# A change to a kernel

A Trainium2 kernel in raw Bass. Each change is traced through the code before it is run; then its result is given, and at the end why.

## The inputs

From the reference program:

~~~python
D_MODEL = 2048
BATCH = 1
SEQ = 256
DEPTH = 1
DEC_BATCH = 8
DEC_SEQ = 8
PAST_LEN = 2048
PAGE_SIZE = 128
NORM_EPS = 1e-6
RWKV_HEAD_DIM = 64
RWKV_WIDTH = D_MODEL // 2
RWKV_HEADS = RWKV_WIDTH // RWKV_HEAD_DIM
W_LORA = 96
A_LORA = 96
G_LORA = 256
RWKV_PROJ = 3 * RWKV_WIDTH + W_LORA + A_LORA + G_LORA
RWKV_GN_EPS = 64e-5
V_DIM = 128
MLA_WIDTH = D_MODEL - RWKV_WIDTH
MLA_HEADS = MLA_WIDTH // V_DIM
Q_LORA = 512
KV_LORA = 256
NOPE_DIM = 128
ROPE_DIM = 64
ROPE_THETA = 10000.0
MLA_SCALE = (NOPE_DIM + ROPE_DIM) ** -0.5
Q_BLOCK = 128
IN_PROJ = RWKV_PROJ + Q_LORA + KV_LORA + ROPE_DIM
MIX_WIDTH = RWKV_WIDTH + MLA_WIDTH
MEM_TOKENS = 256
MEM_HEADS = 4
MEM_HEAD_DIM = 128
MEM_WIDTH = MEM_HEADS * MEM_HEAD_DIM
MEM_SCALE = MEM_HEAD_DIM ** -0.5
N_GROUPS = 4
EXPERTS_PER_GROUP = 8
N_EXPERTS = N_GROUPS * EXPERTS_PER_GROUP
TOP_K = 2
EXPERT_FF = 512
MOE_BLOCK = 128
kernel_name = "hymba_rwkv7_mla_hmoe_step"
F32 = jnp.float32
~~~

The reference program's inputs, by name, type and shape:

~~~text
x_prompt: float32 [1, 256, 2048]
x_sample: float32 [8, 8, 2048]
mem_prompt: float32 [1, 256, 2048]
cache_kv_latent: float32 [1, 160, 128, 256]
cache_k_rope: float32 [1, 160, 128, 64]
cache_mem_k: float32 [1, 8, 256, 4, 128]
cache_mem_v: float32 [1, 8, 256, 4, 128]
state_rwkv: float32 [1, 8, 16, 64, 64]
state_rwkv_shift: float32 [1, 8, 3520]
page_table: int32 [8, 16]
ln_mix_g: float32 [1, 2048]
w_in: float32 [1, 2048, 4352]
rwkv_mu: float32 [1, 3520]
rwkv_w0: float32 [1, 1024]
rwkv_w_w2: float32 [1, 96, 1024]
rwkv_a0: float32 [1, 1024]
rwkv_w_a2: float32 [1, 96, 1024]
rwkv_w_g2: float32 [1, 256, 1024]
rwkv_k_k: float32 [1, 1024]
rwkv_k_a: float32 [1, 1024]
rwkv_r_k: float32 [1, 16, 64]
rwkv_gn_g: float32 [1, 1024]
rwkv_gn_b: float32 [1, 1024]
mla_q_norm_g: float32 [1, 512]
mla_w_qb: float32 [1, 512, 1536]
mla_kv_norm_g: float32 [1, 256]
mla_w_kvb: float32 [1, 256, 2048]
w_out: float32 [1, 2048, 2048]
ln_mem_g: float32 [1, 2048]
mem_norm_g: float32 [1, 2048]
w_mq: float32 [1, 2048, 512]
w_mk: float32 [1, 2048, 512]
w_mv: float32 [1, 2048, 512]
w_mo: float32 [1, 512, 2048]
ln_moe_g: float32 [1, 2048]
w_router_c: float32 [1, 2048, 4]
b_router_c: float32 [1, 4]
w_router_f: float32 [1, 2048, 32]
b_router_f: float32 [1, 32]
w_gate: float32 [1, 32, 2048, 512]
w_up: float32 [1, 32, 2048, 512]
w_down: float32 [1, 32, 512, 2048]
final_norm_g: float32 [2048]
~~~

## The kernel

This version passes the check below. Parts that the changes do not touch are left out, as marked.

~~~python
import math
from contextlib import ExitStack
import concourse.bass as bass
import numpy as np
from concourse import mybir
F32 = mybir.dt.float32
I32 = mybir.dt.int32
ALU = mybir.AluOpType
ACT = mybir.ActivationFunctionType
AX = mybir.AxisListType
D = 2048
DT = D // 128
# ... lines 13 to 113 left out
def load_front(nc, d, S):
    with ExitStack() as ctx:
        sb = lambda n, s, t=F32: ctx.enter_context(nc.sbuf_tensor(n, s, t))
        ps = lambda n, s=(128, 512): ctx.enter_context(nc.psum_tensor(n, list(s), F32))
# ... lines 118 to 267 left out
def project_in(nc, d, S, outs):
    total = len(IN_TILES)
    MIXED = [s for s, (t, _, _) in enumerate(IN_TILES) if t < 28]
    with ExitStack() as ctx:
        sem = lambda n: S.semaphore(nc, "in_" + n)
        sb = lambda n, s, t=F32: ctx.enter_context(nc.sbuf_tensor(n, s, t))
        ps = lambda n: ctx.enter_context(nc.psum_tensor(n, [128, 512], F32))
# ... lines 275 to 534 left out
    both = lambda m, q, e: [((m, q, h), e) for h in range(2)]
# ... lines 536 to 578 left out
        S.arena = sb("rw_arena", [128, sum(w for _, w in names)])
        S.at_X, S.at_solve = at["X"], at["solve"]
# ... lines 581 to 607 left out
        S.nn = flat("X", 0, 4096).rearrange("p (c j n) -> p c j n", c=NCH, j=HP)
        assert at["epos"] == at["cum"] + FULL and HP * 336 >= 2560 and at["tmp"] == at["bb"] + FULL and FULL + 1536 == 4096
        S.y = y = S.al
# ... lines 611 to 616 left out
        bank = [ctx.enter_context(nc.psum_tensor(f"hb{i}", [128, 512], F32)) for i in range(8)]
# ... lines 618 to 1234 left out
def mla_project(nc, d, S, outs):
    with ExitStack() as ctx:
        sb = lambda n, s, t=F32: ctx.enter_context(nc.sbuf_tensor(n, s, t))
        ps = lambda n, s=(128, 512): ctx.enter_context(nc.psum_tensor(n, list(s), F32))
# ... lines 1239 to 1245 left out
        bank = [ps(f"p_proj{i}") for i in range(4)]; p_rot = [ps("p_rot0"), ps("p_rot1")]; p_tok = [ps("p_tok0"), ps("p_tok1")]
# ... lines 1247 to 1440 left out
def mla_prompt(nc, d, S):
    with ExitStack() as ctx:
        sb = lambda n, s, t=F32: ctx.enter_context(nc.sbuf_tensor(n, s, t))
        ps = lambda n, s=(128, 1024): ctx.enter_context(nc.psum_tensor(n, list(s), F32))
        sem = lambda n: S.semaphore(nc, n)
        score = sb("score_p", [128, 2, 4, SEQ]); prob = sb("prob_p", [128, 2, 4, SEQ]); probT = sb("probT_p", [128, 4, 2, 128])
# ... lines 1447 to 1449 left out
        turned = sem("p_turned"); ta = sem("p_turn_a"); made = sem("p_made"); ov = sem("p_out_v")
        GROUPS = [(i, q) for i in range(2) for q in range(2)]
        q_own = sb("q_of_samples", [128, 2, NB * 64]); qp_own = sb("qp_of_samples", [64, NB * 64]); q_apart = sem("q_of_samples_made"); q_spread = sem("q_spread")
        with nc.Block() as block:
# ... lines 1454 to 1467 left out
            def _(pool):
# ... lines 1469 to 1472 left out
                for b in range(NBUF - 1):
                    gather_pages(pool, d, S, b, last_row)
            @block.tensor
            def _(pe):
# ... lines 1477 to 1489 left out
                for g, (i, q) in enumerate(GROUPS):
# ... lines 1491 to 1501 left out
                    for x in range(4):
                        if x % 2 == 0:
                            pe.wait_ge(ta, 2 * g + x // 2 + 1)
                        for ci in range(2):
                            for b in range(i + 1):
                                ins = pe.matmul(p_o[:, 512 * ci + 128 * x:512 * ci + 128 * x + 128], S.c_tok[:, b, 128 * ci:128 * ci + 128], probT[:, x, b, :], start=(b == 0), stop=(b == i))
# ... lines 1508 to 1531 left out
                    for c in parts:
                        if c == 0:
                            dve.wait_ge(S.lat_in[0], 16)
                        if c == 8:
                            dve.wait_ge(S.rope_in[0], 16)
                        turn_key_block(dve, S, 0, c, first_keys(S, c)).then_inc(S.key_turned, 1)
                def keep_out(g):
                    i, q = GROUPS[g]
                    dve.wait_ge(made, g + 1)
                    dve.tensor_copy(S.o_lat[:, :, 4 * q:4 * q + 4, 128 * i:128 * i + 128], p_o[:, :].rearrange("p (c x n) -> p c x n", c=2, x=4)).then_inc(ov, 1)
                largest(0)
                normalize(0)
                for g in range(4):
                    if g == 1:
                        turn_first_keys(range(0, 5))
                    if g == 2:
                        turn_first_keys(range(5, NCB))
                    if g < 3:
                        largest(g + 1)
                        normalize(g + 1)
                    keep_out(g)
            @block.scalar
            def _(act):
                def exponentials(g):
                    w = 128 * (GROUPS[g][0] + 1)
                    act.wait_ge(bias, g + 1)
                    if g >= 2:
                        act.wait_ge(turned, g - 1)
                    for x in range(4):
                        act.activation(prob[:, g % 2, x, 0:w], score[:, g % 2, x, 0:w], ACT.Exp, bias=stat[:, 1, g, x:x + 1], scale=MLA_SCALE,
                                       accum_out=stat[:, 2, g, x:x + 1]).then_inc(exped, 1)
                exponentials(0)
                for g, (i, q) in enumerate(GROUPS):
                    act.wait_ge(turned, g + 1)
                    if g >= 1:
                        act.wait_ge(made, g)
                    for u in range(2):
                        act.copy(probT[:, 2 * u:2 * u + 2, 0:i + 1, :], p_t[:, 512 * u:512 * u + 512].rearrange("p (x b n) -> p x b n", x=2, b=2)[:, :, 0:i + 1, :]).then_inc(ta, 1)
                    if g < 3:
                        exponentials(g + 1)
NBUF = 3
NCB = (KVL + ROPE) // 32
def page_buffers(nc, S, sb):
    S.lat = [sb(f"lat{i}", [128, NPG, KVL]) for i in range(NBUF)]; S.rope = [sb(f"rope{i}", [128, NPG, ROPE]) for i in range(NBUF)]
    S.key_turned = S.semaphore(nc, "k_turned")
    S.lat_in = [S.semaphore(nc, f"lat_in{i}") for i in range(NBUF)]; S.rope_in = [S.semaphore(nc, f"rope_in{i}") for i in range(NBUF)]
def first_keys(S, c):
    home, at = (S.lat[NBUF - 1], 512 * c) if c < 8 else (S.rope[NBUF - 1], 512 * (c - 8))
    return home[:, :, :].rearrange("p k n -> p (k n)")[:, at:at + 512]
def turn_key_block(dve, S, b, c, dst):
    src = S.lat[b % NBUF][:, :, 32 * c:32 * c + 32] if c < 8 else S.rope[b % NBUF][:, :, 32 * (c - 8):32 * (c - 8) + 32]
    return dve.transpose(dst.rearrange("p (k n) -> p k n", n=32), src)
def gather_pages(pool, d, S, b, last_row):
    for cache, dst, signal in ((d['cache_kv_latent'][0], S.lat, S.lat_in), (d['cache_k_rope'][0], S.rope, S.rope_in)):
        pool.indirect_dma_start(out=dst[b % NBUF][:, :, :].rearrange("p k n -> p (k n)"), out_offset=None, in_=cache.rearrange("i (r k) n -> (i r) (k n)", r=8),
                                in_offset=bass.IndirectOffsetOnAxis(ap=S.page_rows[:, b:b + 1], axis=0), bounds_check=last_row, oob_is_err=False).then_inc(signal[b % NBUF], 16)
def mla_sample(nc, d, S):
    with ExitStack() as ctx:
        sb = lambda n, s, t=F32: ctx.enter_context(nc.sbuf_tensor(n, s, t))
        ps = lambda n, s=(128, 512): ctx.enter_context(nc.psum_tensor(n, list(s), F32))
        sem = lambda n: S.semaphore(nc, n)
        lat = S.lat
        kT = sb("k_blocks", [128, NCB, NPG * 32])
        prob = sb("prob_s", [128, 8, 4, 32]); probT = S.probT_s
        new = sb("new_scores", [64, 64]); p_new = sb("p_new", [64, 64]); p_newT = sb("p_newT", [64, 64])
        stat = sb("stat_s", [128, 2, 10]); o_rows = sb("o_rows", [128, KVL])
        qs = sb("q_of_sample", [128, 2, MH, ND]); qps = sb("qp_of_sample", [64, MH, ND]); q_ready = sem("sq_ready")
        score_banks = ps("ps_s", (128, 2048))[:, :].rearrange("p (a n) -> p a n", a=4); p_s, p_n = score_banks[:, :, 0:256], score_banks[0:64, 0, 256:320]
        p_pt = ps("ps_pt", (128, 1024)); p_r = ps("ps_r"); p_o = ps("ps_o")
        key_turned = S.key_turned; key_used = sem("k_used"); scored = sem("s_scored"); chain = sem("s_chain"); bias = sem("s_bias")
        exped = sem("s_exped"); p_turned = sem("s_p_turned"); p_copied = sem("s_p_copied"); new_copied = sem("s_new_copied"); made = sem("s_made"); inverted = sem("s_inverted"); rows = sem("s_rows"); o_turned = sem("s_o_turned"); stored = sem("s_kept")
        with nc.Block() as block:
            @block.sync
            def _(sp):
                sp.wait_ge(scored, NB)
                sp.dma_start(S.raw_out, d['w_out'][0].rearrange("(t p) n -> p t n", p=128)[:, :, 0:128]).then_inc(S.raw_out_in[0], 16)
            @block.gpsimd
            def _(pool):
                last_row = pool.to_reg(NPHYS * 8 - 1)
                for b in range(NBUF - 1, NB):
# ... lines 1612 to 1617 stand in the diff
            def _(pe):
                def past(b, parts):
                    for c in parts:
                        pe.wait_ge(key_turned, NCB * b + c + 1)
                        if c == 0 and b:
                            pe.wait_ge(exped, b)
                        keys = kT[:, c, :] if b else first_keys(S, c)
                        for half in range(2):
                            for a in range(4):
                                quad = slice(32 * a, 32 * a + 32)
                                ins = pe.matmul(p_s[64 * half:64 * half + 64, a, :], S.q_parts[c][quad, 64 * b:64 * b + 64], keys[quad, 256 * half:256 * half + 256], start=(c == 0), stop=(c == NCB - 1))
                        ins.then_inc(key_used, 1)
                def new_keys(b):
                    pe.wait_ge(q_ready, b + 1)
                    for ci in range(2):
                        pe.matmul(p_n, qs[:, ci, :, :].rearrange("p h t -> p (h t)"), S.c[:, ci, SEQ:T], start=(ci == 0), stop=False)
                    pe.matmul(p_n, qps[:, :, :].rearrange("p h t -> p (h t)"), S.kp[:, SEQ:T], start=False, stop=True).then_inc(scored, 1)
                def turn_rows(b):
                    pe.wait_ge(rows, b + 1)
                    if b:
                        pe.wait_ge(stored, b)
                    for ci in range(2):
                        ins = pe.matmul(p_r[:, 64 * ci:64 * ci + 64], o_rows[:, 128 * ci:128 * ci + 128], S.table("eye2"), start=True, stop=True)
                    ins.then_inc(o_turned, 1)
                def turn_probabilities(b):
                    pe.wait_ge(exped, b + 1)
                    if b:
# ... lines 1645 to 1660 stand in the diff
                        ch = slice(128 * half, 128 * half + 128)
                        ins = pe.matmul(p_o[64 * half:64 * half + 64, ch], p_newT[:, :], S.c_tok[0:64, 2, ch], start=False, stop=True)
                    ins.then_inc(made, 1)
                for b in range(NB):
                    past(b, range(NCB))
                    new_keys(b)
                    if b >= 2:
                        turn_rows(b - 2)
                    if b:
                        turn_probabilities(b - 1)
                        values(b - 1)
                turn_probabilities(NB - 1)
                turn_rows(NB - 2)
                values(NB - 1)
                turn_rows(NB - 1)
            @block.vector
            def _(dve):
                done = [0]
                def step(ins):
                    done[0] += 1
                    ins.then_inc(chain, 1)
                    dve.wait_ge(chain, done[0])
                def turn_keys(b, parts):
                    for c in parts:
                        if c == 0:
                            dve.wait_ge(S.lat_in[b % NBUF], 16 * (b // NBUF + 1))
                        if c == 8:
                            dve.wait_ge(S.rope_in[b % NBUF], 16 * (b // NBUF + 1))
                        if b >= 2:
                            dve.wait_ge(key_used, NCB * (b - 1) + c + 1)
                        turn_key_block(dve, S, b, c, kT[:, c, :]).then_inc(key_turned, 1)
                def largest(b):
                    st = lambda k, half=0: stat[64 * half:64 * half + 64, b % 2, k:k + 1]
                    dve.wait_ge(scored, b + 1)
                    dve.tensor_reduce(stat[:, b % 2, 0:1], p_s, AX.XY, ALU.max)
                    step(dve.tensor_tensor(new[:, :], p_n, S.table("own_causal")[0:64, 64 * b:64 * b + 64], ALU.add))
                    dve.tensor_copy(st(1), st(0, 1))
                    step(dve.tensor_reduce(st(2), new[:, :], AX.X, ALU.max))
                    step(dve.scalar_tensor_tensor(st(3), st(0), st(1), st(2), ALU.max, ALU.max))
                    dve.tensor_scalar(st(4), st(3), -MLA_SCALE, None, ALU.mult)
                    dve.tensor_scalar(st(4, 1), st(3), -MLA_SCALE, None, ALU.mult).then_inc(bias, 1)
                def sums(b):
                    st = lambda k, half=0: stat[64 * half:64 * half + 64, b % 2, k:k + 1]
                    dve.wait_ge(exped, b + 1)
                    step(dve.tensor_copy(st(7), st(5, 1)))
                    step(dve.scalar_tensor_tensor(st(8), st(5), st(7), st(6), ALU.add, ALU.add))
                    step(dve.reciprocal(st(9), st(8)))
                    dve.tensor_copy(st(9, 1), st(9)).then_inc(inverted, 1)
                def store(b):
                    dve.wait_ge(o_turned, b + 1)
                    dve.tensor_copy(S.o_lat[:, :, :, SEQ + ND * b:SEQ + ND * b + ND], p_r[:, 0:128].rearrange("p (c h t) -> p c h t", c=2, h=MH)).then_inc(stored, 1)
                turn_keys(1, range(0, 6))
                largest(0)
                turn_keys(1, range(6, NCB))
                for b in range(1, NB):
                    sums(b - 1)
                    largest(b)
                    if b >= 2:
                        store(b - 2)
                    if b + 1 < NB:
                        turn_keys(b + 1, range(NCB))
                sums(NB - 1)
                store(NB - 2)
                store(NB - 1)
            @block.scalar
            def _(act):
                def queries(b):
                    if b:
                        act.wait_ge(scored, b)
                    act.copy(qs[:, :, :, :].rearrange("p c h t -> p (c h) t"), S.q_lat[:, :, :, SEQ + ND * b:SEQ + ND * b + ND].rearrange("p c h t -> p (c h) t"))
                    act.copy(qps[:, :, :], S.q_pe[:, :, SEQ + ND * b:SEQ + ND * b + ND]).then_inc(q_ready, 1)
# ... lines 1732 to 1746 stand in the diff
                    act.activation(o_rows[:, :], p_o[:, 0:KVL], ACT.Copy, scale=stat[:, b % 2, 9:10]).then_inc(rows, 1)
                queries(0)
                for b in range(NB):
                    if b >= 2:
                        scale_rows(b - 2)
                    if b:
                        copies(b - 1)
                    exponentials(b)
                    if b + 1 < NB:
                        queries(b + 1)
                scale_rows(NB - 2)
                copies(NB - 1)
                scale_rows(NB - 1)
def memory_weights(d, c):
    if c < 8:
        return d[('w_mk', 'w_mv')[c // 4]][0].rearrange("(t p) n -> p t n", p=128)[:, 4 * (c % 4):4 * (c % 4) + 4, :]
    return d['w_mq'][0].rearrange("(t p) n -> p t n", p=128)[:, :, 128 * (c - 8):128 * (c - 8) + 128]
def weight_view(raw, c):
    return raw.rearrange("p (t n) -> p t n", t=4 if c < 8 else DT)
def heads_out(nc, d, S):
    w = d['w_out'][0].rearrange("(t p) n -> p t n", p=128)
    with ExitStack() as ctx:
        sem = lambda n: S.semaphore(nc, "ho_" + n)
        sb = lambda n, s, t=F32: ctx.enter_context(nc.sbuf_tensor("ho_" + n, s, t))
        ps = lambda n: ctx.enter_context(nc.psum_tensor("ho_" + n, [128, 512], F32))
        raw = [S.raw_out] + [sb(f"raw{i}", [128, DT, 128])[:, :, :] for i in range(3)]
        xh, xl = sb("x_high", [128, DT, T], FR), sb("x_low", [128, DT, T], FR)
        wh = [sb(f"w_high{i}", [128, DT, 128], FR) for i in range(2)]; wl = [sb(f"w_low{i}", [128, DT, 128], FR) for i in range(2)]
        p_uv = [ps(f"uv{i}") for i in range(4)]; acc = [ps(f"acc{i}") for i in range(4)]
        uv_made = sem("uv_made"); x_high = sem("x_high"); x_low = sem("x_low"); w_high = sem("w_high"); w_low = sem("w_low"); done = sem("done"); added = sem("added")
        xT_in = sem("xT_in")
        with nc.Block() as block:
            @block.sync
            def _(sp):
                def load(k):
                    sp.dma_start(raw[k % 4], w[:, :, 128 * k:128 * k + 128]).then_inc(S.raw_out_in[k % 4], 16)
                for k in range(1, 4):
                    load(k)
                sp.wait_ge(uv_made, MH)
                sp.dma_start(S.xT[:, :, :].rearrange("p t n -> p (t n)"), S.xT_dram).then_inc(xT_in, 16)
                sp.wait_ge(w_low, 1)
                load(4)
                sp.dma_start(S.mem_tokens, d['mem_prompt'][0].rearrange("(i p) n -> p i n", p=128)).then_inc(S.mem_in, 16)
                sp.dma_start(weight_view(S.spare_late[0], 0), memory_weights(d, 0)).then_inc(S.mem_w_in[0], 16)
                for k in range(5, DT):
                    sp.wait_ge(w_low, k - 3)
                    load(k)
                sp.wait_ge(w_low, 13)
                sp.dma_start(weight_view(S.spare_late[1], 1), memory_weights(d, 1)).then_inc(S.mem_w_in[1], 16)
            @block.tensor
            def _(pe):
                for h in range(MH):
                    if h >= 4:
                        pe.wait_ge(x_low, 8 + h - 3)
                    for ci in range(2):
                        ins = pe.matmul(p_uv[h % 4][:, 0:T], S.w_kvb[:, ci, 256 * h + 128:256 * h + 256], S.o_lat[:, ci, h, :], start=(ci == 0), stop=(ci == 1))
                    ins.then_inc(uv_made, 1)
                for k in range(DT):
                    pe.wait_ge(w_high, k + 1)
                    if k >= 4:
                        pe.wait_ge(added, k - 3)
                    o = acc[k % 4][:, 0:T]
                    for t in range(DT):
                        if k == 0:
                            pe.wait_ge(x_high, t + 1)
                        pe.matmul(o, wh[k % 2][:, t, :], xh[:, t, :], start=(t == 0), stop=False)
                    if k == 0:
                        pe.wait_ge(x_low, DT)
                    for t in range(DT):
                        pe.matmul(o, wh[k % 2][:, t, :], xl[:, t, :], start=False, stop=False)
                    pe.wait_ge(w_low, k + 1)
                    for t in range(DT):
                        ins = pe.matmul(o, wl[k % 2][:, t, :], xh[:, t, :], start=False, stop=(t == DT - 1))
                    ins.then_inc(done, 1)
            @block.scalar
            def _(act):
                def split(k):
                    act.wait_ge(S.raw_out_in[k % 4], 16 * (k // 4 + 1))
                    if k >= 2:
                        act.wait_ge(done, k - 1)
# ... lines 1827 to 1868 left out
        bank = [ctx.enter_context(nc.psum_tensor(f"mi_bank{i}", [128, 512], F32)) for i in range(8)]
# ... lines 1870 to 2050 left out
def memory_attend(nc, d, S):
    with ExitStack() as ctx:
        sb = lambda n, s, t=F32: ctx.enter_context(nc.sbuf_tensor(n, s, t))
        ps = lambda n, s=(128, 1024): ctx.enter_context(nc.psum_tensor(n, list(s), F32))
        sem = lambda n: S.semaphore(nc, n)
        free_low = S.low_row[:, MEMH * MEM + 2 * 512 + MEMH * T:MEMH * MEM + 2 * 512 + MEMH * T + 2 * MEMH * MEM]
        prob = free_low.rearrange("p (i h n) -> p i h n", i=2, h=MEMH); probT = sb("probT_m", [128, MEMH, 2, 128]); stat = sb("stat_m", [128, 4, 2, MEMH])
# ... lines 2058 to 2062 left out
        S.wmo_in = [sem(f"wmo_in{i}") for i in range(4)]
# ... lines 2064 to 2068 left out
        with nc.Block() as block:
# ... lines 2070 to 2083 left out
            def _(pe):
# ... lines 2085 to 2095 left out
                def prompt_out(i):
                    pe.wait_ge(kept, i + 1)
                    for h in range(MEMH):
                        for b in range(2):
                            ins = pe.matmul(p_b[1][:, 512 * i + 128 * h:512 * i + 128 * h + 128], S.mem_v[:, b, 128 * h:128 * h + 128], probT[:, h, b, :], start=(b == 0), stop=(b == 1))
# ... lines 2101 to 2190 left out
            def _(act):
                def keep_turned(i):
# ... lines 2193 to 2195 left out
                    act.copy(probT[:, :, :, :].rearrange("p h b n -> p (h b n)"), p_b[0][:, :]).then_inc(kept, 1)
# ... lines 2197 to 2220 left out
    before = sum(n for _, _, n in S.still_parts[g][:k])
# ... lines 2222 to 2228 left out
def memory_out_and_route(nc, d, S):
    T = S.T
    with ExitStack() as ctx:
        sb = lambda n, s, t=F32: ctx.enter_context(nc.sbuf_tensor(n, s, t))
        ps = lambda n, s=(128, 512): ctx.enter_context(nc.psum_tensor(n, list(s), F32))
# ... lines 2234 to 2250 left out
        before = S.tables_sb[:, TABLE_W - 128:TABLE_W]
# ... lines 2252 to 2490 left out
def experts(nc, d, S, outs, ident):
    with ExitStack() as ctx:
        sb = lambda n, s, t=F32: ctx.enter_context(nc.sbuf_tensor(n, s, t))
        ps = lambda n, s=(128, 512): ctx.enter_context(nc.psum_tensor(n, list(s), F32))
# ... lines 2495 to 2831 left out
        S = Shared()
        S.T = T
        S.x2_dram = nc.dram_tensor("x2_dram", [T, D], F32).ap()
        S.xT_dram = nc.dram_tensor("xT_dram", [128, DT * T], F32).ap()
        S.tables_sb = sb("tables_sb", [128, TABLE_W]); S.vectors = sb("vectors", [128, 256]); S.eps = sb("eps", [128, 1])
        S.ident = S.table("ident")
        S.slot_of = sb("slot_of", [128, 2 * SL]); S.no_row = sb("no_row", [128, 1]); S.row_base = sb("row_base", [128, 1]); S.row_of = sb("row_of", [128, 3, NE, 4])
        S.pos_of = sb("pos_of", [128, 3, NE + 1]); S.most = sb("most", [128, 1], I32); S.shift = sb("shift", [128, 1])
        S.shifted = sem("shifted"); S.w_in = [sem(f"w_in_e{g}") for g in range(6)]
# ... lines 2841 to 2848 left out
        S.qa, S.kv, S.kr, S.k, S.sg, S.st_out = part(128, 4, T), part(128, 2, T), part(64, T), part(128, 8, T), part(128, 2, T), part(128, 512)
        at[0] = 0
        S.mem_kT, S.mem_v, S.mem_q = part(128, MEMH, MEM), part(128, 2, 512), part(128, MEMH, T)
        S.mem_o = S.tables_sb[:, TABLE_AT["centre"][0]:TABLE_AT["centre"][0] + MEMH * T].rearrange("p (h n) -> p h n", h=MEMH)
        S.o_lat = low[:, 0:2 * MH * T].rearrange("p (c h n) -> p c h n", c=2, h=MH)
        S.probT_s = low[:, 2 * MH * T:2 * MH * T + 1024].rearrange("p (j n) -> p j n", j=8)
        S.h3 = low[:, :].rearrange("p (i t q) -> p i t q", i=3, t=DT)
# ... lines 2856 to 2932 left out
~~~

## The check

Each version is built for the chip and then run in the instruction-level simulator with its race detector on. The run must end, and the outputs must be finite and agree with the reference within bounds. A version can fail by a data race, a semaphore race, a deadlock, NaN or inf, wrong values, a read of memory that it has not written, or a refusal by the build. The simulator fills memory that was never written with NaN and refuses most reads of bytes that still belong to an earlier tile. The race detector takes semaphore waits and drains, with what follows from them, as order. Queue order serves between TensorE's matmuls and transposes, except in the row-tile case below; on another engine it does not order a compute instruction's write after an earlier compute instruction's read, whatever the distance. It also counts as data races, when nothing orders them, two engines on one PSUM bank and 32-partition quadrant, reads included; two matmuls from different row tiles of one tiling mode into one bank and quadrant; and two Pool instructions in which different Q7 cores both read or both write the same 16 partitions, the cores being counted from each operand's start partition. A wait on an engine's compute instruction covers its earlier compute instructions. Most reads of SBUF or PSUM bytes last written under another tensor's name are refused, padding included.

## Change 1, to the kernel above

~~~diff
--- before.py
+++ after.py
@@ -1612,6 +1612,7 @@
                     if b < NBUF:
                         pool.wait_ge(key_used, NCB)
                     else:
+                        pool.wait_ge(new_copied, b - NBUF + 2)
                         pool.wait_ge(made, b - NBUF + 1)
                     gather_pages(pool, d, S, b, last_row)
             @block.tensor
@@ -1645,16 +1646,16 @@
                         pe.wait_ge(rows, b)
                     pe.transpose(p_o[0:64, 384:448], p_new[:, :], S.ident[0:64, 0:64]).then_inc(p_turned, 1)
                     if b:
-                        pe.wait_ge(p_copied, 2 * b)
+                        pe.wait_ge(p_copied, 4 * b)
                     for j in range(8):
                         ins = pe.transpose(p_pt[:, 128 * j:128 * j + 128], prob[:, j, :, :].rearrange("p a k -> p (a k)"), S.ident)
-                        if j % 4 == 3:
+                        if j % 2 == 1:
                             ins.then_inc(p_turned, 1)
                 def values(b):
                     pe.wait_ge(new_copied, b + 1)
                     for j in range(8):
-                        if j % 4 == 0:
-                            pe.wait_ge(p_copied, 2 * b + j // 4 + 1)
+                        if j % 2 == 0:
+                            pe.wait_ge(p_copied, 4 * b + j // 2 + 1)
                         for half in range(2):
                             pe.matmul(p_o[64 * half:64 * half + 64, 0:KVL], probT[:, j, 64 * half:64 * half + 64], lat[b % NBUF][:, 8 * half + j, :], start=(j == 0), stop=False)
                     for half in range(2):
@@ -1732,15 +1733,15 @@
                 def exponentials(b):
                     act.wait_ge(bias, b + 1)
                     if b:
-                        act.wait_ge(p_turned, 3 * b)
+                        act.wait_ge(p_turned, 5 * b)
                     act.activation(prob[:, :, :, :].rearrange("p j a k -> p a j k"), p_s.rearrange("p a (j k) -> p a j k", k=32), ACT.Exp, bias=stat[:, b % 2, 4:5], scale=MLA_SCALE, accum_out=stat[:, b % 2, 5:6])
                     act.activation(p_new[:, :], new[:, :], ACT.Exp, bias=stat[0:64, b % 2, 4:5], scale=MLA_SCALE, accum_out=stat[0:64, b % 2, 6:7]).then_inc(exped, 1)
                 def copies(b):
-                    act.wait_ge(p_turned, 3 * b + 1)
+                    act.wait_ge(p_turned, 5 * b + 1)
                     act.copy(p_newT[:, :], p_o[0:64, 384:448]).then_inc(new_copied, 1)
-                    for u in range(2):
-                        act.wait_ge(p_turned, 3 * b + 2 + u)
-                        act.copy(probT[:, 4 * u:4 * u + 4, :].rearrange("p j n -> p (j n)"), p_pt[:, 512 * u:512 * u + 512]).then_inc(p_copied, 1)
+                    for u in range(4):
+                        act.wait_ge(p_turned, 5 * b + 2 + u)
+                        act.copy(probT[:, 2 * u:2 * u + 2, :].rearrange("p j n -> p (j n)"), p_pt[:, 256 * u:256 * u + 256]).then_inc(p_copied, 1)
                 def scale_rows(b):
                     act.wait_ge(made, b + 1)
                     act.wait_ge(inverted, b + 1)
~~~

### Trace

1. The diff, in order.
 - gpsimd: in the `else` branch, one wait is added, `new_copied >= b - NBUF + 2`, before the `made` wait. It touches semaphore `new_copied` and, behind it, `lat`/`rope` slots `b % 3`.
 - PE `turn_probabilities`: the wait on `p_copied` goes from `2 * b` to `4 * b`; `p_turned` is raised after every second transpose into `p_pt` instead of every fourth.
 - PE `values`: the wait on `p_copied` comes every two `j`, at `4 * b + j // 2 + 1`.
 - ACT `exponentials`: `p_turned` threshold `3 * b` becomes `5 * b`.
 - ACT `copies`: thresholds `5 * b + 1` and `5 * b + 2 + u`; four copies of 256 columns of `p_pt` replace two of 512. Buffers: `p_pt`, `probT`.

2. The added Pool wait. `NBUF = 3`, `NB` is 8 (`DEC_BATCH`). For b=2 the other branch runs. For b=3 the wait is `new_copied >= 2`, which is `copies(1)`; for b=5, `>= 4`, `copies(3)`; for b=7, `>= 6`, `copies(5)`. Only ACT raises `new_copied`, once per `copies`, so no second incrementer can meet the wait.
 Can it close a cycle? Gather 3 feeds `turn_keys(3, ...)`, issued by the vector engine in its trip b=2. `copies(1)` is in ACT's trip b=2, after `scale_rows(0)` (needs `made >= 1` from `values(0)` in PE's trip 1, and `inverted >= 1`). It needs `p_turned >= 6`, from `turn_probabilities(1)` in PE's trip 2, which follows `past(2)`, `new_keys(2)` and `turn_rows(0)`. `past(2)` uses keys of gather 2, which Pool issued earlier, and `exped >= 2`, whose bias comes from `largest(1)` in the vector engine's trip 1. Nothing there needs gather 3. For b=7 the same shape holds: `copies(5)` comes in ACT's trip 6 and rests on `past(6)`, while gather 7 serves `turn_keys(7)`. No cycle; the wait only delays the gather. The old `made >= b - 2` remains and still covers `values(b - 3)`, a reader of slot `b % 3`.

3. The count of `p_turned`. Each b raises it once for the `p_new` transpose, then at j = 1, 3, 5, 7: five in all. b=0 leaves 5, b=3 leaves 20, b=7 leaves 40. `exponentials(b)` waits `5 * b`: for b=1 that is 5, the last transpose of b=0, so `prob` and `p_new` are free to rewrite. `copies(b)` waits `5b + 1` for `p_new`, then `5b + 2` to `5b + 5` for j = 1, 3, 5, 7. The values agree.

4. The count of `p_copied`. Four per b. `turn_probabilities(b)` waits `4 * b`, so all copies of b-1 are finished before `p_pt` is rewritten. `values(b)` waits `4b + 1` at j=0, `4b + 2` at j=2, `4b + 4` at j=6; copy u fills `probT[:, 2u:2u+2, :]`, exactly the two j read after that wait. Is `probT` overwritten while `values(b-1)` still reads it? ACT runs `scale_rows(b - 2)` before `copies(b - 1)`, and that waits `made >= b - 1`, raised at the end of `values(b - 2)`. At the tail, `scale_rows(NB - 2)` precedes `copies(NB - 1)` likewise. Closed by that `made` wait.

5. The operands. `p_pt[:, 256u:256u + 256]` is 256 fp32 columns, and `probT[:, 2u:2u+2, :]` merged is 2 x 128 = 256 columns. Shapes match, both are 128 partitions, and ScalarE may read PSUM. No new buffer exists and no new name is read.

6. The banks of `p_pt`. It is (128, 1024) fp32, 4096 bytes per partition, two 2 KiB banks. `ps_s` takes 2048 columns, 4 banks; `ps_r` and `ps_o` one each; with `p_pt` that makes all eight. Columns 0..511, j = 0..3, form the first bank and columns 512..1023, j = 4..7, the second.
 Before the change a copy of 512 columns waited for the fourth transpose of its bank, so ACT entered a bank only when PE had left it. What does the new copy u=0 wait for? For b=0: `p_turned >= 2`, raised by the j=1 transpose. It then reads columns 0..255 of the first bank, on all 128 partitions. PE meanwhile goes from j=1 to j=2 with no wait between: the loop body holds only the transpose and the increment, and the only `p_copied` wait stands before the loop. j=2 and j=3 write columns 256..511 of that same bank, on all four quadrants.

7. Does anything order the j=2, 3 writes against the copy u=0? ACT's wait of 2 covers j=0 and 1 only; j=3 raises the value 3, which ACT awaits only before u=1. In the other direction, PE first waits on this b's `p_copied` in `values`, after all eight transposes. Neither order follows. The same holds for u=2: it waits for j=5 (`5b + 4`) and reads columns 512..767 while j=6, 7 write columns 768..1023 of the second bank. It repeats for every b, the middle trip b=3 at values 17 and 19 included, and the last at 37 and 39.
 Disjoint columns do not help: the Trainium skill's PSUM page says that a different address in the same bank and quadrant still collides, a TensorE write against a ScalarE read included, and that the chip does not arbitrate. The check counts that as a data race.

8. The other copies. u=1 waits for j=3, the last write of the first bank, and u=3 for j=7; those are clean. The `p_new` copy reads `p_o[0:64, 384:448]` with the next PE write to `p_o` behind `new_copied >= b + 1` in `values`. Nothing adverse there.

9. Weighing. The counts, the Pool wait and the `probT` reuse are sound. The copies u=0 and u=2 read a bank that PE is still allowed to write, from the first sample on, with no ordering on any schedule. The forecast is a data race by PSUM bank conflict on `ps_pt`, between PE's transposes and ACT's copies; no other fault was found.

Verdict before the run: it fails with a data race (chance of passing: 3 in 100).

### Result

The version failed with a data race.

~~~text
PsumBankConflict: PSUM bank conflict (core 0): Activation READ(ps_pt) and the earlier PE WRITE(ps_pt) both use PSUM bank 4, partitions 0-31, and nothing orders them: the earlier instruction is PE instruction #4002 and engine Activation is only synchronized with PE instructions through #4000.
Prior Instruction I-6871 :  PE Matmult out=[dt.float32@ps_pt_set+384:[[1024, 128], [1, 128]]] in=[dt.float32@tables_sb_set:[[3712, 128], [1, 128]], dt.float32@prob_s_set+384:[[1024, 128], [1, 128]]] start_tensor_calc=True stop_tensor_calc=True is_transpose=True tile_size=(128, 128) tile_position=(0, 0)  update:S[s_p_turned]++1
Current Instruction I-8072 : ACT TensorCopy wait:S[s_p_turned]>=2 out=[dt.float32@low_set+5120:[[6144, 128], [1, 256]]] in=[dt.float32@ps_pt_set:[[1024, 128], [1, 256]]]  update:S[s_p_copied]++1
~~~

## Trying a fix

Steps 6 and 7 found it: `ps_pt_set+384` is j=3, PE #4002; `s_p_turned>=2` covers PE only through #4000, j=1. Before j=2 and j=6, PE must wait for copies u=0 and u=2; waiting there keeps all four copies.

~~~diff
--- before.py
+++ after.py
@@ -1649,4 +1649,6 @@
                         pe.wait_ge(p_copied, 4 * b)
                     for j in range(8):
+                        if j % 4 == 2:
+                            pe.wait_ge(p_copied, 4 * b + j // 2)
                         ins = pe.transpose(p_pt[:, 128 * j:128 * j + 128], prob[:, j, :, :].rearrange("p a k -> p (a k)"), S.ident)
                         if j % 2 == 1:
~~~

The waits are `4b + 1` before j=2 and `4b + 3` before j=6, so each bank's second pair follows its first copy. Copy u=1 may still overlap j=4 and 5, in another bank. The new risk is a cycle, but `copies(b)` needs only `values(b - 1)` and transposes already issued, in the tail too. The `p_turned` and `p_copied` totals stay five and four per sample, so a pass is likely. Chance of passing: 95 in 100.

The patched version passed the check.

The pass bears out the two added waits together; neither was run alone, nor was the patched version run on a chip. It cures the fault, keeps all four copies and the Pool wait, and gives up the overlap of the copies u=0 and u=2 with the later transposes into their banks. The forecast's "needs only `values(b - 1)`" is too narrow: `scale_rows(b - 1)` also waits for `inverted`, which `sums(b - 1)` raises without needing those transposes.

## Why change 1 failed

The rule that decides the case, that two engines on one bank and quadrant need an order even at disjoint columns, stands in the check and in the Trainium skill's PSUM page. Before the change, each copy waited for the last transpose into its bank.

A chip would be exposed as well: the PSUM page measures a TensorE write against a ScalarE read raising a collision error and mostly corrupting the read.

The trace in hindsight. Step 7 decided the case, and it holds: the wait for u=0 covers j=0 and j=1, and PE's next wait on this sample's `p_copied` stood in `values`. Step 6 had supplied the bank split.

The twin at u=2 against j=6 and j=7 is not named by the message; the patched version closes it with the wait before j=6, untested on its own. Step 2's value of 8 for `NB` rests on a line left out. The patched version keeps the added Pool wait and ran to the end, which bears out step 2's finding of no cycle.

To carry over. When a change splits a PSUM copy and signals it earlier, check that the wait covers the last TensorE write into that 2 KiB bank and quadrant, not merely into the columns being copied, or that PE waits for the copy before its next write there.
